# A change to a kernel

A Trainium2 kernel in Tile. Each change is traced through the code before it is run; then its result is given, and at the end why.

## The inputs

From the reference program:

~~~python
D_MODEL = 1024
BATCH = 1
SEQ = 256
DEPTH = 2
N_EVEN = (DEPTH + 1) // 2
N_ODD = DEPTH // 2
EPS = 1e-6
ROPE_THETA = 10000.0
D_FF = -(-(8 * D_MODEL) // (3 * 256)) * 256
CONV_WIDTH = D_MODEL // 2
POOL_WIDTH = D_MODEL - CONV_WIDTH
POOL_WINDOWS = (2, 4, 8, 16)
POOL_GROUP = POOL_WIDTH // len(POOL_WINDOWS)
SHORT_CONV_K = 3
EVEN_IN = 3 * CONV_WIDTH + POOL_WIDTH
HEAD_DIM = 64
NSA_WIDTH = D_MODEL // 2
NSA_HEADS = NSA_WIDTH // HEAD_DIM
NSA_KV_GROUPS = 2
GROUP_SIZE = NSA_HEADS // NSA_KV_GROUPS
KV_WIDTH = NSA_KV_GROUPS * HEAD_DIM
CMP_BLOCK = 32
CMP_STRIDE = 16
CMP_HIDDEN = 4 * HEAD_DIM
SEL_BLOCK = 64
N_SELECT = 8
WINDOW = 512
Q_BLOCK = 128
FORCE_SCORE = 1e4
NEG = -1e30
TINY = 1e-30
CONF_WIDTH = D_MODEL - NSA_WIDTH
CONF_K = 31
ODD_PARTS = (NSA_WIDTH, KV_WIDTH, KV_WIDTH, KV_WIDTH, KV_WIDTH, KV_WIDTH, KV_WIDTH,
             3 * NSA_HEADS, 2 * CONF_WIDTH)
ODD_IN = sum(ODD_PARTS)
DEPTH_2 = 1
W_BR = D_MODEL // 2
N_BRANCH = 3
MOBA_BLOCK = 256
def setup_inputs(seed=0):
    out = dict(first_inputs(seed))
    for name, value in second_inputs(seed + 1).items():
        if name != "x":
            out[name + "_2"] = value
    return out
def setup_inputs(seed=0):
    import zlib
    import numpy as np
    out = dict(_drawn_inputs(seed))
    spreads = {}
    factors = {'q_norm': 8.0,
     'k_norm': 8.0,
     'cmp_pos': 5.177,
     'conf_dw_b': 6.494,
     'conf_ln_g': 5.13,
     'conf_ln_b': 8.0,
     'ln_g_2': 8.0,
     'qk_g_2': 8.0,
     'sinks_2': 59.579,
     'rel_bias_2': 3.526}
    for name, (base, spread) in spreads.items():
        noise = np.random.default_rng([zlib.crc32(name.encode()), seed]).standard_normal(out[name].shape)
        drawn = base * np.exp(spread * noise) if base else spread * noise
        out[name] = jnp.asarray(drawn.astype(out[name].dtype))
    for name, factor in factors.items():
        out[name] = (out[name] * factor).astype(out[name].dtype)
    return out
~~~

## The kernel

This version passes the check below. Parts that the changes do not touch are left out, as marked.

~~~python
import math
from contextlib import ExitStack
import numpy as np
import concourse.bass as bass
import concourse.tile as tile
from concourse import mybir
from concourse._compat import with_exitstack
F32 = mybir.dt.float32
F32R = mybir.dt.float32r
AF = mybir.ActivationFunctionType
ALU = mybir.AluOpType
AX = mybir.AxisListType
PSUM = bass.MemoryType.PSUM
DRAM = bass.MemoryType.DRAM
P = 128
D = 1024
T = 256
KT = D // P
DFF = 2816
HD = 64
# ... lines 21 to 23 left out
NB = DFF // 256
# ... lines 25 to 27 left out
VEC = {}
_o = 0
for _n, _w in (("g_mix0", 8), ("g_ffn0", 8), ("g_mix1", 8), ("g_ffn1", 8), ("g_2", 8),
               ("conv_a", 12), ("pool_scale", 4), ("conf_dw", 124), ("conf_dw_b", 4),
               ("conf_ln_g", 4), ("conf_ln_b", 4), ("cmp_pos", 32), ("qk_g", 6)):
    VEC[_n] = (_o, _o + _w)
    _o += _w
NVEC = _o
# ... lines 36 to 40 left out
NROW = _o
def _chunks(w, cols):
    k, c = w.shape
# ... lines 44 to 46 left out
    return np.asarray(v).reshape(-1, P).T
def _bucket(dist):
    dist = np.maximum(dist, 0)
    ratio = np.log(np.maximum(dist, 1).astype(np.float32) / np.float32(16)) / np.float32(math.log(2048 / 16))
    large = np.minimum(16 + (ratio * np.float32(16)).astype(np.int32), 31)
    return np.where(dist < 16, dist, large)
# ... lines 53 to 62 stand in the diff
    cs = np.stack([np.cos(ang), np.sin(ang)], 1).astype(np.float32)
    c["rope"] = cs.reshape(2, P, 2, 32).transpose(1, 0, 2, 3).reshape(P, 128).copy()
    p = np.arange(P)[:, None]
    k = np.arange(T)[None, :]
    c["causal"] = np.where(k <= P + p, 0.0, BIG).astype(np.float32)
    n = np.arange(32)[None, None, :]
    pos = (np.arange(2)[None, :, None] * P + np.arange(P)[:, None, None])
    ok = (n < 15) & (16 * n + 31 <= pos)
    ok = np.concatenate([ok, ok], 2)
    c["cmp_add"] = np.where(ok, 0.0, BIG).astype(np.float32).reshape(P, 128)
    c["cmp_mul"] = ok.astype(np.float32).reshape(P, 128)
    dist = 255 - np.arange(LB)
    hot = np.zeros((33, 5, LB), np.float32)
# ... lines 76 to 78 left out
    for g, ok in enumerate(oks):
# ... lines 80 to 83 left out
def pack(x, norm_mix, norm_ffn, ffn_gate, ffn_up, ffn_down, w_in_even, conv_a, pool_w, pool_scale,
         w_out_even, w_in_odd, q_norm, k_norm, cmp_pos, cmp_w1, cmp_w2, conf_dw, conf_dw_b,
# ... lines 86 to 88 left out
    a["x"] = np.ascontiguousarray(x[0].T.reshape(KT, P, T).transpose(1, 0, 2).reshape(P, KT * T))
# ... lines 90 to 93 left out
    a["w_even_out"] = np.concatenate([w_out_even[0][512:], w_out_even[0][:512]]).reshape(KT, P, D)
# ... lines 95 to 102 left out
    kv = {n: wo[:, 512 + i * P:512 + (i + 1) * P] for i, n in enumerate(("kc", "vc", "ks", "vs", "kw", "vw"))}
# ... lines 104 to 116 left out
    qa, ka, va, ga, qb, kb, vb, gb, qc, kc, vc, gc, gl = (w2[:, off[i]:off[i + 1]] for i in range(13))
# ... lines 118 to 126 left out
    a["w_out2"] = w_out_2[0].reshape(KT, P, D)
    vec = {"g_mix0": _tiles(norm_mix[0]), "g_mix1": _tiles(norm_mix[1]),
           "g_ffn0": _tiles(norm_ffn[0]), "g_ffn1": _tiles(norm_ffn[1]), "g_2": _tiles(ln_g_2[0]),
# ... lines 130 to 134 left out
           "cmp_pos": cmp_pos[0].reshape(2, 16, P).transpose(2, 0, 1).reshape(P, 32),
           "qk_g": np.concatenate([qk_g_2[0].T, qk_g_2[0].T], 0)}
    a["vec"] = np.ascontiguousarray(np.concatenate([vec[n] for n in VEC], 1))
    cnt = np.stack([1.0 / np.minimum(np.arange(T) + 1, w) for w in WINDOWS]).astype(np.float32)
    a["cntinv"] = cnt.reshape(1, 4 * T)
    row = {"q_norm": q_norm[0], "k_norm": k_norm[0].reshape(-1), "sinks": sinks_2[0]}
    a["row"] = np.concatenate([row[n] for n in ROW])[None, :]
    a["relb"] = np.concatenate([rel_bias_2.T, np.ones((1, 40), np.float32)], 0)
    a.update(constants())
    a["odd_c"] = np.concatenate([a.pop(n) for n in ("rope", "cmp_add", "cmp_mul", "fold", "cmp_w2", "w_gt")], 1)
# ... lines 145 to 150 left out
LEAD = 4
FIRST = 2
LOADED = 4
WORDS_R = 21 * 1024
WORDS_F = 27 * 1024
UNIT = 32
ENGINES = ("pe", "act", "vec", "pool", "sp")
TASK_P = 3
DENSE_P = 5
# ... lines 160 to 166 stand in the diff
CMP_P = 2
LANES = (2, 2, 1, 2)
ATT_BANKS = 3
class Task:
    def __init__(self, gen, prio):
        self.gen, self.prio = gen, prio
        self.ready, self.eng = 0.0, None
        self.want = self.cond = None
        self.done = False
        self.last = self.out = None
class Need:
    def __init__(self, get, what=None):
        self.get, self.what = get, what
def after(*ts):
    return Need(lambda: (max((t.ready for t in ts), default=0.0), None) if all(t.done for t in ts) else None,
                [getattr(t.gen, "__name__", "") for t in ts])
# ... lines 183 to 186 left out
class Sched:
    def __init__(self):
        self.free = dict.fromkeys(ENGINES, 0.0)
        self.dma = 0.0
        self.cur_ready = self.event = 0.0
        self.tasks = []
        self.cur = None
    def spawn(self, gen, prio=None, ready=None):
        t = Task(gen, prio if prio is not None else (self.cur.prio if self.cur else TASK_P))
        c = self.cur
        if ready is not None:
            t.ready = ready
        elif c is not None:
            t.ready, t.eng = c.ready, c.eng
        self.tasks.append(t)
        self.step(t, None)
        return t
    def step(self, t, value):
        outer, self.cur = self.cur, t
# ... lines 206 to 220 left out
        self.cur = outer
# ... lines 222 to 262 left out
        self.free[e] = t.ready = s + cost
# ... lines 264 to 272 left out
        t.ready, t.eng, t.base = self.dma + latency, "dma", s
class Arena:
    def __init__(self, sched, tile, words):
        self.s, self.tile = sched, tile
        self.n = words // UNIT
        self.used = np.zeros(self.n, bool)
        self.rt = np.zeros(self.n)
        self.blocks = {}
    def __repr__(self):
        return f"<{self.tile.name} {UNIT * int((~self.used).sum())} {[UNIT * n for _, n in self.blocks.values()]}>"
    def get(self, shape, top=False):
        words = int(np.prod(shape))
        n = -(-words // UNIT)
        def get():
# ... lines 287 to 294 left out
            at = int(ok[i])
# ... lines 296 to 303 left out
    def release(self, ap, when):
        at, n = self.blocks.pop(ap.offset)
        self.used[at:at + n] = False
        self.rt[at:at + n] = when
class Banks:
    def __init__(self, tiles, quota):
        self.free = [(0.0, i) for i in range(len(tiles))]
        self.tiles, self.quota = tiles, quota
        self.kind = {}
# ... lines 313 to 334 left out
def _span(x):
    lo = x.offset % x.ap[0][0]
# ... lines 337 to 339 left out
class Engine:
    def __init__(self, sched, name, real):
        self.s, self.name, self.real = sched, name, real
# ... lines 343 to 357 left out
    return ap.tensor.name.startswith("bank")
class Pe(Engine):
    def matmul(self, o, lhsT, rhs, start, stop, tiled=False):
        n, m = size(rhs), size(lhsT)
        if rhs.dtype == F32R:
            c = max(n / 2400, 0.094 if m > 64 else 0.05) + 0.002
        elif tiled:
            c = n / 1200 + 0.02
        else:
            c = max(n / 600, 0.2 if m > 64 else 0.11) + 0.004
        self.s.op("pe", c, o, ())
        self.s.log("pe", self.real.matmul(o, lhsT=lhsT, rhs=rhs, start=start, stop=stop, skip_group_check=True))
    def transpose(self, o, x, ident):
        self.s.op("pe", x.shape[0] / 1200 + 0.002, o, ())
        self.s.log("pe", self.real.transpose(o, x, ident))
# ... lines 373 to 400 left out
    def c_memset(self, a, k):
        return 0.035 + size(a[0]) / 1200
class Sp(Engine):
    def dma_start(self, o, i, cost=None):
        n = int(np.prod(o.shape)) * 4
# ... lines 406 to 419 stand in the diff
    const = ctx.enter_context(tc.tile_pool(name="const", bufs=1))
    ps = ctx.enter_context(tc.tile_pool(name="ps", bufs=1, space=PSUM))
    dp = ctx.enter_context(tc.tile_pool(name="dp", bufs=1, space=DRAM))
    ctx.enter_context(tc.manual_schedule())
    S = Sched()
    spawn = S.spawn
    act, vec, pool = Act(S, "act", nc.scalar), Vec(S, "vec", nc.vector), Pool(S, "pool", nc.gpsimd)
    pe, sp = Pe(S, "pe", nc.tensor), Sp(S, "sp", nc.sync)
    eng = {"act": act, "vec": vec, "pool": pool}
    arena = {F32: Arena(S, const.tile([P, WORDS_F], F32, name="mem_f"), WORDS_F),
             F32R: Arena(S, const.tile([P, WORDS_R], F32R, name="mem_r"), WORDS_R)}
    banks = Banks([ps.tile([P, 512], F32, name=f"bank{i}") for i in range(8)], {"att": ATT_BANKS, "o": 2})
    def mem(*shape, dt=F32, top=False):
        return arena[dt].get(shape, top)
    def bank(kind=None):
        return banks.get(kind)
    def two(b):
        return b.rearrange("p (m t) -> p m t", m=2)
    def free(*aps):
        when = S.cur.ready
        for ap in aps:
            if psum(ap):
                banks.release(ap, when)
            else:
                arena[ap.dtype].release(ap, when)
    def bc(ap, shape):
        return ap.to_broadcast(shape)
    def f32(ap):
        return ap.bitcast(F32)
    def copy(e, o, i, scale=None):
        if e == "act":
            if scale is None:
# ... lines 452 to 454 left out
        elif scale is None:
            vec.tensor_copy(o, i)
        else:
            vec.tensor_scalar(o, i, scale, None, op0=ALU.mult)
    def mark(l):
        MODELT.append((l, dict(S.free)))
# ... lines 461 to 468 stand in the diff
        split_t, used_t = [], []
    st = Stream()
    def count(times, n):
# ... lines 472 to 478 stand in the diff
            yield "sp"
            parts = FIRST if n < 2 else 1
# ... lines 481 to 487 stand in the diff
        yield count(st.used_t, n + 1 - LEAD)
        yield count(st.split_t, n)
        wh = yield mem(HALF, dt=F32R)
        wl = yield mem(HALF, dt=F32R)
        parts = FIRST if n < 2 else 1
        w = HALF // parts
        st.wr[n] = [wh, wl, w, [None] * parts]
        def part(i):
            c = slice(i * w, (i + 1) * w)
            e = yield ("vec", "pool")
            eng[e].tensor_tensor(out=wl[:, c], in0=wf[:, c], in1=f32(wh[:, c]), op=ALU.subtract)
            st.wr[n][3][i] = S.cur.ready
        ts = []
        for i in range(parts):
            yield "act"
            if i == 0:
                st.split_t.append(S.start(S.cur, "act"))
            act.activation(wh[:, i * w:(i + 1) * w], wf[:, i * w:(i + 1) * w], AF.Copy)
            ts.append(spawn(part(i)))
        yield ts
        free(wf)
    class Half:
        def __init__(self, later=0):
            self.n = st.used + later
        def there(self, c0):
            def get():
                r = st.wr.get(self.n)
                if r is None or r[3][c0 // r[2]] is None:
                    return None
                return r[3][c0 // r[2]], None
# ... lines 518 to 529 stand in the diff
    def features_into(o, h, kts=KT, c0=0):
        for c in range(kts // 4):
            w = Half()
            for j in range(4):
                k = c0 + 4 * c + j
                yield w.there(j * 256)
                yield h.there(k)
                for m in range(2):
                    yield "pe"
                    mm3(o[:, m], w.at(j * 256 + m * P, P), h.at(k), k == 0 and m == 0, k == h.n - 1)
            w.spent()
    def features(h):
        b = yield bank()
        yield from features_into(two(b), h, h.n)
        return b
    def tokens(h):
        b = yield bank()
        o = two(b)
        for c in range(2):
            w = Half()
            for j in range(4):
                k = 4 * c + j
                yield w.there(j * 256)
                yield h.there(k)
                for t in range(2):
                    yield "pe"
                    mm3(o[:, t], h.at(k, slice(t * P, (t + 1) * P)), w.at(j * 256, 256), k == 0 and t == 0, k == KT - 1)
# ... lines 557 to 564 stand in the diff
            self.hi = yield mem(KT, T, dt=F32R, top=True)
            self.lo = yield mem(KT, T, dt=F32R, top=True)
            self.s = yield mem(2, T)
# ... lines 568 to 574 stand in the diff
            for k in (2 * j, 2 * j + 1):
                self.made[k] = spawn(self.parts(k), 0)
            self.sq.append(spawn(self.squares(j), 2))
# ... lines 578 to 583 stand in the diff
            vec.scalar_tensor_tensor(out=self.lo[:, k], in0=xT[:, k], scalar=vc(self.g, k),
                                     in1=f32(self.hi[:, k]), op0=ALU.mult, op1=ALU.subtract)
        def squares(self, j):
            xs = xT[:, 2 * j:2 * j + 2]
            if j == 0:
                yield "act"
                act.activation(self.s, xs, AF.Square)
            else:
# ... lines 592 to 596 left out
                pool.tensor_tensor(out=self.s, in0=self.s, in1=q, op=ALU.add)
                free(q)
        def stat(self):
            yield self.sq
            o = yield bank()
# ... lines 602 to 608 left out
            vec.tensor_scalar(ms, o[:, 0:2], 1.0 / D, EPS, op0=ALU.mult, op1=ALU.add)
# ... lines 610 to 613 left out
            yield "pe"
            for t in range(2):
                pe.transpose(o[:, t * P:(t + 1) * P], bc(self.rc[:, t:t + 1], [P, P]), ident)
            yield "act"
            act.activation(self.rb[:, 0], o[:, :T], AF.Copy)
            free(o, self.s)
# ... lines 620 to 625 stand in the diff
        yield "vec"
        vec.tensor_tensor(out=xT[:, 2 * n:2 * n + 2], in0=xT[:, 2 * n:2 * n + 2], in1=two(b), op=ALU.add)
        free(b)
        if nxt is not None:
            nxt.pair(n)
    def split2(hi, lo, x, scale=None):
        e = yield "act"
        act.activation(hi, x, AF.Copy, scale=1.0 if scale is None else scale)
        yield "vec"
        if scale is None:
            vec.tensor_tensor(out=lo, in0=x, in1=f32(hi), op=ALU.subtract)
        else:
            vec.scalar_tensor_tensor(out=lo, in0=x, scalar=scale, in1=f32(hi), op0=ALU.mult, op1=ALU.subtract)
    def operand(*bufs, made=None):
        return Operand([b[:, 0, k] for b in bufs for k in range(4)], [b[:, 1, k] for b in bufs for k in range(4)], made)
    def project_out(y, ks, then):
        acc = []
        for i, k in enumerate(ks[:-2]):
            w = Half()
            yield y.there(k)
            if i == 0:
                for _ in range(4):
                    acc.append((yield bank()))
            for m in range(8):
                yield w.there(m * P)
                yield "pe"
                mm3(two(acc[m // 2])[:, m % 2], w.at(m * P, P), y.at(k), i == 0 and m % 2 == 0, False)
            w.spent()
        ws = Half(), Half(1)
        for k in ks[-2:]:
            yield y.there(k)
        for n in range(4):
            for j, w in enumerate(ws):
                for m in (2 * n, 2 * n + 1):
                    yield w.there(m * P)
# ... lines 661 to 666 left out
    def ffn(nrm, nxt):
# ... lines 668 to 690 left out
        def down(blk):
            first, last = blk == 0, blk == NB - 1
# ... lines 693 to 719 left out
        for blk in range(NB):
# ... lines 721 to 733 left out
    def even(nrm, nxt):
# ... lines 735 to 743 left out
        def pooled(b, j):
# ... lines 745 to 751 left out
            cur, width = pt, 1
            res = {}
            for lev in range(1, 5):
# ... lines 755 to 759 left out
                lo = 2 * width - 1
# ... lines 761 to 765 left out
                cur, width = nx, 2 * width
# ... lines 767 to 844 left out
        vec.scalar_tensor_tensor(out=v, in0=ss, scalar=1.0 / HD, in1=bc(ec[:, :, None], [P, 2, nh]),
                                 op0=ALU.mult, op1=ALU.add)
# ... lines 847 to 850 left out
        vec.tensor_tensor(out=dst.rearrange("p t (h d) -> p t h d", h=nh), in0=b.rearrange("p t (h d) -> p t h d", h=nh),
                          in1=bc(r[:, :, :, None], [P, 2, nh, HD]), op=ALU.mult)
# ... lines 853 to 863 left out
    class Head:
        def __init__(self, hh, groups, sink=None, gate=None, prio=TASK_P):
            self.hh, self.groups, self.sink, self.gate = hh, groups, sink, gate
            self.pT = [None] * len(groups)
            self.prio = prio
            self.t = [None] * len(groups)
# ... lines 870 to 931 left out
    def values(o, pair, g, vs, left):
        while any(h.t[g] is None for h in pair):
            yield Need(lambda: (0.0, None) if all(h.t[g] is not None for h in pair) else None)
        yield [h.t[g] for h in pair]
        yield "pe"
        first, last = not left[0], left[1] == 1
        left[:] = True, left[1] - 1
        for kt in range(2):
            for hh, h in enumerate(pair):
                cols = slice(0, T) if kt == 0 else slice(P, T)
                src = h.pT[g][:, :T] if kt == 0 else h.pT[g][:, T:384]
# ... lines 943 to 945 left out
    def rope_tables(tabs, i, gain, scale):
        ct, st_ = (tabs[:, 2 * i + j].rearrange("p (t c d) -> p t c d", t=2, c=2) for j in range(2))
        cs = C["rope"].rearrange("p (t c d) -> p t c d", t=2, c=2)
        for hf in range(2):
# ... lines 950 to 954 left out
            vec.scalar_tensor_tensor(out=ct[:, :, hf], in0=cs[:, :, 0], scalar=scale, in1=g[hf],
# ... lines 956 to 958 left out
        return ct, st_
    def rotate(y, tabs, nh):
        ct, st_ = tabs
        w = yield mem(2, nh * HD)
# ... lines 963 to 970 left out
        for t in range(2):
            vec.tensor_tensor(out=y[:, t].rearrange("p (h e) -> p h e", h=nh),
                              in0=y[:, t].rearrange("p (h e) -> p h e", h=nh),
                              in1=bc(ct[:, t].rearrange("p c d -> p (c d)")[:, None, :], [P, nh, HD]), op=ALU.mult)
        vec.tensor_tensor(out=y, in0=y, in1=w, op=ALU.add)
        free(w)
    def gelu(dst, src, n):
        x = yield mem(n)
        t = yield mem(n)
        yield "act"
        act.activation(x, src, AF.Copy)
        act.activation(t, src, AF.Square)
        yield "vec"
        vec.tensor_scalar(t, t, 0.044715, 1.0, op0=ALU.mult, op1=ALU.add)
        vec.tensor_tensor(out=t, in0=t, in1=x, op=ALU.mult)
        yield "act"
        act.activation(t, t, AF.Tanh, scale=math.sqrt(2.0 / math.pi))
        yield "vec"
        vec.scalar_tensor_tensor(out=t, in0=t, scalar=1.0, in1=x, op0=ALU.add, op1=ALU.mult)
        yield "act"
# ... lines 991 to 1002 stand in the diff
        S2["tabm"] = tabs
        wt = yield mem(2, 192, dt=F32R)
        S2["gtw"] = wt
        S2["tabs"] = []
        for i, (gain, sc) in enumerate(((row("q_norm"), -0.125), (row("k_norm")[:, 0:64], 1.0),
                                        (row("k_norm")[:, 64:128], 1.0), (None, 1.0))):
            yield "vec"
            S2["tabs"].append(rope_tables(tabs, i, gain, sc))
        yield from split2(wt[:, 0], wt[:, 1], C["w_gt"])
    def odd(nrm, nxt):
        h = nrm.h
        yield S2["prep"]
        y_att = yield mem(2, 4, T, dt=F32R, top=True)
        y_conf = yield mem(2, 4, T, dt=F32R, top=True)
        tq, tks, tkw, tkc = S2["tabs"]
        M = {"made": [None] * 8}
        K = 31
        zc = yield mem(4, T, top=True)
        zp4 = yield mem(4, K - 1 + T, top=True)
        def conv(b, i):
            yield nrm.there()
            u = yield mem(2, T)
            yield "vec"
            vec.tensor_tensor(out=u, in0=two(b), in1=nrm.rb2, op=ALU.mult)
# ... lines 1027 to 1031 left out
            vec.scalar_tensor_tensor(out=zp[:, K - 1:], in0=u[:, 1], scalar=1.0, in1=u[:, 0], op0=ALU.add, op1=ALU.mult)
# ... lines 1033 to 1035 left out
            act.activation(z, zp[:, K - 1:], AF.Identity, scale=vc("conf_dw", 31 * i + 30), bias=vc("conf_dw_b", i))
# ... lines 1037 to 1039 left out
        def tap(e, i, k, o):
            src, w = zp4[:, i, k:k + T], vc("conf_dw", 31 * i + k)
# ... lines 1042 to 1049 left out
        def taps_pool(i, ks):
# ... lines 1051 to 1056 left out
            def add(t):
                yield "pool"
                pool.tensor_tensor(out=acc, in0=acc, in1=t, op=ALU.add)
                free(t)
# ... lines 1061 to 1077 left out
        def conformer(ts):
# ... lines 1079 to 1112 left out
            for t in range(2):
                pe.transpose(row2[:, t * P:(t + 1) * P], bc(rc[:, t:t + 1], [P, P]), ident)
            def channel(i):
# ... lines 1116 to 1120 left out
                if e == "act":
                    act.activation(z, z, AF.Identity, scale=vc("conf_ln_g", i), bias=vc("conf_ln_b", i))
                else:
                    vec.tensor_scalar(z, z, vc("conf_ln_g", i), vc("conf_ln_b", i), op0=ALU.mult, op1=ALU.add)
# ... lines 1125 to 1127 left out
                vec.scalar_tensor_tensor(out=z, in0=t, scalar=1.0, in1=z, op0=ALU.add, op1=ALU.mult)
                free(t)
                yield from split2(y_conf[:, 0, i], y_conf[:, 1, i], z, 0.5)
            M["made"][4:] = [spawn(channel(i), CONF_P + i / 16) for i in range(4)]
            yield M["made"][4:]
            free(zc, small, b2)
        def kv_tokens(b):
            yield nrm.there()
            kvc = yield mem(2, 2, P)
            o = two(b)
            for t in range(2):
                e = yield ("act", "vec")
                copy(e, kvc[:, t].rearrange("p a b -> p (a b)"), o[:, t], nrm.rc[:, t:t + 1])
            free(b)
            kc = yield mem(2, P)
            yield "vec"
            vec.tensor_copy(kc, kvc[:, :, 0])
# ... lines 1145 to 1199 stand in the diff
            free(b)
# ... lines 1201 to 1225 stand in the diff
            yield "act"
# ... lines 1227 to 1246 stand in the diff
            y = yield mem(2, 256)
            yield from heads_rstd(two(b), nrm.ec, 4, y)
            free(b)
            yield from rotate(y, tq, 4)
            yield from transposed(y, 2, qT[:, 2 * j:2 * j + 2])
            free(y)
        def k_heads(b):
            yield nrm.there()
            y = yield mem(2, 256)
            yield from heads_rstd(two(b), nrm.ec, 4, y)
            free(b)
            ts = [spawn(rotate(y[:, :, 128 * i:128 * i + 128], (tks, tkw)[i], 2)) for i in range(2)]
            yield ts
            yield from transposed(y, 2, kT)
            free(y)
        def v_heads(b):
            yield nrm.there()
            o = two(b)
# ... lines 1265 to 1268 left out
        def gates():
            gth, gtl = S2["gtw"][:, 0], S2["gtw"][:, 1]
            b = yield bank()
            for k in range(KT):
                c = slice(24 * k, 24 * k + 24)
                yield "pe"
                mm3(b[:24, :T], (gth[:, c], gtl[:, c]), h.at(k), k == 0, k == KT - 1)
# ... lines 1276 to 1279 left out
            o = two(b)
# ... lines 1281 to 1290 left out
        def cmp_probs(ts):
# ... lines 1292 to 1334 left out
            M["pcT"] = pcT
        def pair(i):
            need = ("k", "v", "g", "q0" if i < 2 else "q1")
            yield Need(lambda: (0.0, None) if all(n in done for n in need) else None)
            yield [done[n] for n in need]
            if i >= LANES[0]:
                yield Need(lambda: (0.0, None) if i - LANES[0] in ran else None)
                yield ran[i - LANES[0]]
            ob = yield bank("o")
            o = ob[:, :T]
            pv, left = [], [False, 3]
            for w in range(2):
                hs = [Head(hh, [(qT[:, i], kT[:, w], C["causal"])],
                           gate=gt[:, :, (hh * 4 + i) * 3 + 1 + w], prio=S.cur.prio) for hh in range(2)]
                hts = [spawn(hd.run()) for hd in hs]
                vs = [lambda kt, c0=w * 128 + hh * HD: V[:, kt, c0:c0 + HD] for hh in range(2)]
                pv.append(spawn(values(o, hs, 0, vs, left)))
# ... lines 1352 to 1356 left out
            pr = slice((i % 2) * 64, (i % 2) * 64 + 64)
            yield "pe"
            pe.matmul(o, lhsT=M["vblk"][pr], rhs=M["pcT"][pr, i // 2], start=False, stop=True)
            yield from split2(y_att[:, 0, i], y_att[:, 1, i], o)
            free(ob)
        kT = yield mem(2, T)
        V = yield mem(2, T)
        qT = yield mem(4, T)
        gt = yield mem(2, 24)
# ... lines 1366 to 1372 stand in the diff
        def later():
# ... lines 1374 to 1380 stand in the diff
        M["made"][:4] = [spawn(pair(i), TASK_P + i / 16) for i in range(4)]
        lt = spawn(later(), TASK_P)
        ct = []
        call = spawn(cmp_all(), CMP_P)
        for c in ODD_SEQ:
# ... lines 1386 to 1396 stand in the diff
        yield done["g"]
        nrm.end()
        yield from nxt.begin()
        y = operand(y_att, y_conf, made=M["made"])
        yield from project_out(y, ODD_OUT, lambda b, n: residual(b, n, nxt))
        free(y_att, y_conf, qT, kT, V, gt, M["vblk"], M["pcT"], M["kcT"], S2["consts"], S2["tabm"], S2["gtw"])
        nrm.close()
    def bias_tables():
        d = dp.tile([40, 32, LB], F32, name="bias_d")
        hots = yield mem(5, LB)
        yield "sp"
        sp.dma_start(hots[:33], A["hot"].rearrange("p (g d) -> p g d", g=5))
        ts = []
        for g in range(5):
            b = yield bank()
            yield "pe"
            pe.matmul(b[:8, :LB], lhsT=C["relb"][:, 8 * g:8 * g + 8], rhs=hots[:33, g], start=True, stop=True)
# ... lines 1414 to 1417 left out
            yield "sp"
            sp.dma_start(d[8 * g:8 * g + 8], bc(t[:8], [8, 32, LB]), cost=1.5)
# ... lines 1420 to 1423 left out
    def bias_load(h0, step_):
        b = yield mem(2, T)
        yield "sp"
        src = S2["bias"][:, :, :]
        for a in range(4):
            sp.dma_start(b[32 * a:32 * a + 32], bass.AP(
                tensor=src.tensor, offset=src.offset + h0 * 32 * LB + 127 - 32 * a,
                ap=[[LB - 1, 32], [32 * LB * step_, 2], [1, T]]), cost=0.4)
        return b
    def second(nrm):
# ... lines 1434 to 1456 left out
        def project(gi):
# ... lines 1458 to 1460 left out
            ts = []
# ... lines 1462 to 1469 left out
        def project_c():
# ... lines 1471 to 1473 left out
            ts = []
# ... lines 1475 to 1482 left out
        def silu_gate():
# ... lines 1484 to 1497 left out
            ts = []
# ... lines 1499 to 1502 left out
        def heads(bt, groups, sgt, biases, deps, lanes, shared=False, sinks=False):
            sg, st_ = sgt
            made = [None] * 4
# ... lines 1506 to 1515 left out
            def pair(i):
# ... lines 1517 to 1525 left out
                for hh in range(2):
                    hd = hh * 4 + i if shared else 2 * i + hh
# ... lines 1528 to 1546 left out
            def whole():
# ... lines 1548 to 1605 left out
        for g in range(3):
            x_, d_ = yield from project(2)
            gb.append(x_)
# ... lines 1609 to 1619 left out
        y = operand(*fin, made=[m for m in mg[2] for _ in range(2)])
        ot = out.rearrange("p (k t) -> p k t", k=KT)
        def store(b, n):
            yield from residual(b, n, None)
            yield "sp"
            sp.dma_start(ot[:, 2 * n:2 * n + 2], xT[:, 2 * n:2 * n + 2])
        yield from project_out(y, range(KT), store)
    for i in range(8):
        plan(A["w_even"][i])
    seq.extend(A["w_even_out"][k] for k in range(KT))
    def plan_ffn(l):
        for b in range(NB):
            plan(A[f"gate{l}"][b])
            plan(A[f"up{l}"][b])
            if b:
                plan(A[f"down{l}"][b - 1])
        plan(A[f"down{l}"][NB - 1])
# ... lines 1637 to 1646 stand in the diff
        for c in range(4):
            plan(A["w_in2"][33 + 4 * i + c])
            seq.append(A["w_br"][4 * i + c])
    for c in list(range(6)) + [27, 28] + list(range(6, 24)) + [29, 30, 24, 25, 26, 31, 32]:
        plan(A["w_in2"][c])
    plan_branch(0)
    plan_branch(1)
    plan_branch(2)
    seq.extend(A["w_out2"][k] for k in range(KT))
    C = {}
    vecs = const.tile([P, NVEC], F32, name="vecs")
    xT = const.tile([P, KT, T], F32, name="xT")
    ident = const.tile([P, P], F32, name="ident")
    C["row"] = const.tile([P, NROW], F32, name="rows")
    C["causal"] = const.tile([P, T], F32, name="causal")
    C["relb"] = const.tile([33, 40], F32, name="relb")
    ones_c = const.tile([P, 1], F32, name="ones_c")
    half = const.tile([P, 8], F32, name="half")
    warm = const.tile([P, 1], F32, name="warm")
    def vc(n, i=None):
        a, b = VEC[n]
        return vecs[:, a:b] if i is None else vecs[:, a + i:a + i + 1]
# ... lines 1669 to 1675 stand in the diff
        vec.memset(half, -0.5)
        mark("even")
        act.activation(warm, ones_c, AF.Copy)
        yield from n0.begin()
        def first(j):
            yield Need(lambda: (0.0, None) if st.issued > j else None)
            yield "sp"
            if j == 0:
                sp.dma_start(vecs, A["vec"])
            sp.dma_start(xT[:, 2 * j:2 * j + 2], A["x"][:, 512 * j:512 * j + 512].rearrange("p (k t) -> p k t", k=2))
            n0.pair(j)
        spawn(loader(), 1, 0.0)
        for j in range(4):
            spawn(first(j), 0, 0.0)
        def consts():
            yield Need(lambda: (0.0, None) if len(n0.sq) == 4 else None)
            yield "sp"
            sp.dma_start(ident, A["ident"])
            sp.dma_start(C["row"], A["row"].to_broadcast([P, NROW]))
            sp.dma_start(C["causal"], A["causal"])
            sp.dma_start(C["relb"], A["relb"])
        spawn(consts(), 2, 0.0)
        yield from even(n0, nf0)
# ... lines 1699 to 1701 left out
        yield from ffn(nf0, n1)
        mark("odd")
        yield from odd(n1, nf1)
        mark("ffn1")
        yield from ffn(nf1, n2)
        mark("second")
        yield S2["tabt"]
        yield from second(n2)
# ... lines 1710 to 1731 left out
~~~

## The check

Each version is built for the chip and then run in the instruction-level simulator with its race detector on. The run must end, and the outputs must be finite and agree with the reference within bounds. A version can fail by a data race, a semaphore race, a deadlock, NaN or inf, wrong values, a read of memory that it has not written, or a refusal by the build. The simulator fills memory that was never written with NaN and refuses most reads of bytes that still belong to an earlier tile. Tile gives a tile its slot at its first write; tiles of one tag take their slots in the order in which the code first writes them, while other ready work may be reordered; a deadlock over slots is found when the kernel is built.

## Change 1, to the kernel above

~~~diff
--- before.py
+++ after.py
@@ -53,10 +53,10 @@
 def constants():
     c = {}
     c["ident"] = np.eye(P, dtype=np.float32)
-    fold = np.zeros((P, P), np.float32)
+    fold = np.zeros((P, 2 * P), np.float32)
     for r in range(P):
         for q in range(P):
-            fold[r, q] = 1.0 if r % 64 == q % 64 else 0.0
+            fold[r, r // 64 * P + q] = 1.0 if r % 64 == q % 64 else 0.0
     c["fold"] = fold
     inv = (1.0 / (np.float32(10000.0) ** (np.arange(0, HD, 2, dtype=np.float32) / np.float32(HD)))).astype(np.float32)
     ang = np.arange(T, dtype=np.float32)[:, None] * inv[None, :]
@@ -160,7 +160,8 @@
 FILL_P = 9
 TAPS_P = 2.5
 POOL_TAPS = (12, 12, 12, 12)
-ODD_SEQ = ('q0', 'c0', 'k', 'c3', 'q1', 'g', 'kv', 'c1', 'c2', 'v', 'h0', 'h1')
+ODD_SEQ = ('q0', 'c0', 'k', 'c3', 'q1', 'g', 'kv', 'c1', 'c2', 'v', 'h')
+PLAIN = ()
 ODD_W = {"kv": 0, "q0": 1, "q1": 2, "k": 3, "v": 4, "c0": 5, "c1": 6, "c2": 7, "c3": 8}
 ODD_OUT = (4, 5, 6, 7, 0, 1, 2, 3)
 CONF_P = 3
@@ -406,14 +407,14 @@
         self.s.transfer(n / 360e3 if cost is None else cost)
         self.real.dma_start(o, i)
 class Operand:
-    def __init__(self, hi, lo, made):
-        self.hi, self.lo, self.made = hi, lo, made
+    def __init__(self, hi, lo, made, x=None):
+        self.hi, self.lo, self.made, self.x = hi, lo, made, x
         self.n = len(hi)
     def there(self, k):
         m = self.made
         return Need(lambda: (m[k].ready, None) if m[k] is not None and m[k].done else None, "operand")
     def at(self, k, s=slice(None)):
-        return self.hi[k][:, s], self.lo[k][:, s]
+        return self.hi[k][:, s], self.lo[k][:, s], self.x and self.x[k][:, s]
 @with_exitstack
 def block_kernel(ctx: ExitStack, tc: tile.TileContext, A, out):
     nc = tc.nc
@@ -461,8 +462,12 @@
         MARKS.append((l, nc.vector.memset(half[:, 0:1], -0.5).ins.name))
     HALF = 1024
     seq = []
-    def plan(src):
-        seq.extend(src[:, i * HALF:(i + 1) * HALF] for i in range(2))
+    plain = set()
+    def plan(src, whole=False):
+        for i in range(src.shape[1] // HALF):
+            if whole:
+                plain.add(len(seq))
+            seq.append(src[:, i * HALF:(i + 1) * HALF])
     class Stream:
         used = issued = 0
         wr = {}
@@ -472,7 +477,7 @@
         return Need(lambda: None if len(times) < n else ((times[n - 1] if n > 0 else 0.0), None))
     def loader():
         for n in range(len(seq)):
-            yield count(st.split_t, n + 1 - LOADED)
+            yield count(st.split_t, n + 1 - LOADED) if n not in plain else count(st.used_t, n - 1 - LEAD)
             if 0 < n < 4:
                 yield Need(lambda: (0.0, None) if len(n0.sq) > n - 1 else None)
             wf = yield mem(HALF)
@@ -481,7 +486,11 @@
             w = HALF // parts
             for i in range(parts):
                 sp.dma_start(wf[:, i * w:(i + 1) * w], seq[n][:, i * w:(i + 1) * w], cost=1.46 / parts)
-            spawn(splitter(n, wf), lambda n=n: (0, 2, 4, 8)[min(max(n - st.used, 0), 3)])
+            if n in plain:
+                st.wr[n] = [wf, None, HALF, [S.cur.ready]]
+                st.split_t.append(S.free["sp"])
+            else:
+                spawn(splitter(n, wf), lambda n=n: (0, 2, 4, 8)[min(max(n - st.used, 0), 3)])
             S.cur.ready, S.cur.eng = S.free["sp"], "sp"
             st.issued += 1
     def splitter(n, wf):
@@ -518,12 +527,18 @@
             return Need(get, "weights")
         def at(self, c0, w):
             wh, wl = st.wr[self.n][:2]
-            return wh[:, c0:c0 + w], wl[:, c0:c0 + w]
+            return wh[:, c0:c0 + w], None if self.n in plain else wl[:, c0:c0 + w]
         def spent(self):
-            free(*st.wr.pop(self.n)[:2])
+            wh, wl = st.wr.pop(self.n)[:2]
+            free(wh)
+            if wl is not None:
+                free(wl)
             st.used += 1
             st.used_t.append(S.cur.ready)
     def mm3(o, a, b, first, last):
+        if a[1] is None or b[1] is None:
+            pe.matmul(o, lhsT=a[-1] if a[1] is not None else a[0], rhs=b[-1] if b[1] is not None else b[0], start=first, stop=last)
+            return
         pe.matmul(o, lhsT=a[0], rhs=b[0], start=first, stop=False)
         pe.matmul(o, lhsT=a[1], rhs=b[0], start=False, stop=False)
         pe.matmul(o, lhsT=a[0], rhs=b[1], start=False, stop=last)
@@ -557,8 +572,8 @@
             w.spent()
         return b
     class Norm:
-        def __init__(self, g):
-            self.g = g
+        def __init__(self, g, whole=False):
+            self.g, self.whole = g, whole
             self.sq = []
             self.made = [None] * KT
         def begin(self):
@@ -568,7 +583,10 @@
             self.cols = yield mem(6)
             self.rb = yield mem(1, T)
             self.t = None
-            self.h = Operand([self.hi[:, k] for k in range(KT)], [self.lo[:, k] for k in range(KT)], self.made)
+            if self.whole:
+                self.x = yield mem(KT, T, top=True)
+            self.h = Operand([self.hi[:, k] for k in range(KT)], [self.lo[:, k] for k in range(KT)], self.made,
+                             [self.x[:, k] for k in range(KT)] if self.whole else None)
         def there(self):
             return Need(lambda: (self.t.ready, None) if self.t and self.t.done else None, "norm")
         def pair(self, j):
@@ -578,6 +596,11 @@
             if j == 3:
                 self.t = spawn(self.stat(), 1)
         def parts(self, k):
+            if self.whole:
+                yield "vec"
+                vec.tensor_scalar(self.x[:, k], xT[:, k], vc(self.g, k), None, op0=ALU.mult)
+                yield from split2(self.hi[:, k], self.lo[:, k], self.x[:, k])
+                return
             yield "act"
             act.activation(self.hi[:, k], xT[:, k], AF.Copy, scale=vc(self.g, k))
             yield "vec"
@@ -620,6 +643,8 @@
             self.rb2 = bc(self.rb, [P, 2, T])
         def end(self):
             free(self.hi, self.lo)
+            if self.whole:
+                free(self.x)
         def close(self):
             free(self.cols, self.rb)
     def residual(b, n, nxt):
@@ -991,12 +1016,12 @@
         act.activation(dst, t, AF.Copy, scale=0.5)
         free(x, t)
     def odd_prep():
-        consts = yield mem(960)
+        consts = yield mem(1088)
         S2["consts"] = consts
         yield "sp"
         sp.dma_start(consts, A["odd_c"])
         c0 = 0
-        for n, w in (("rope", 128), ("cmp_add", 128), ("cmp_mul", 128), ("fold", P), ("cmp_w2", 256), ("w_gt", 192)):
+        for n, w in (("rope", 128), ("cmp_add", 128), ("cmp_mul", 128), ("fold", 2 * P), ("cmp_w2", 256), ("w_gt", 192)):
             C[n] = consts[:, c0:c0 + w]
             c0 += w
         tabs = yield mem(8, P)
@@ -1145,55 +1170,52 @@
             def flat(i):
                 if i == 0:
                     yield from rotate(kc, tkc, 2)
-                fh = yield mem(16, P, dt=F32R)
                 ff = yield mem(16, 64)
                 yield "pool"
                 pool.memset(ff, 0.0)
                 tok = kc if i == 0 else kvc[:, :, 1]
+                tb = yield bank()
+                yield "pe"
                 for g in range(2):
-                    to = yield bank()
-                    yield "pe"
                     for t in range(2):
                         for q in range(2):
-                            pe.matmul(to[q * HD:(q + 1) * HD, t * P:(t + 1) * P],
-                                      lhsT=tok[:, t, g * HD:(g + 1) * HD], rhs=ident, start=True, stop=True, tiled=True)
-                    yield "vec"
-                    for par in range(2):
-                        pp = slice(par * HD, par * HD + HD)
-                        a, _ = VEC["cmp_pos"]
-                        tv = to[pp, :T].rearrange("p (n jj r) -> p n jj r", jj=8, r=2)
-                        for jh in range(2):
-                            src = tv[:, jh:jh + 15, :, par].rearrange("p n jj -> p jj n")
-                            pos = vecs[pp, a + i * 16 + jh * 8:a + i * 16 + jh * 8 + 8]
-                            vec.tensor_tensor(out=ff[pp, jh * 8:jh * 8 + 8, g * 32:g * 32 + 15], in0=src,
+                            pe.matmul(tb[q * HD:(q + 1) * HD, g * T + t * P:g * T + (t + 1) * P],
+                                      lhsT=tok[:, t, g * HD:(g + 1) * HD], rhs=ident, start=g == 0 and t == 0,
+                                      stop=True, tiled=True)
+                for par in range(2):
+                    pp = slice(par * HD, par * HD + HD)
+                    a, _ = VEC["cmp_pos"]
+                    tv = tb[pp].rearrange("p (g n jj r) -> p g n jj r", g=2, jj=8, r=2)
+                    fv = ff[pp].rearrange("p j (g n) -> p g j n", g=2)
+                    for jh in range(2):
+                        pos = vecs[pp, a + i * 16 + jh * 8:a + i * 16 + jh * 8 + 8]
+                        yield "vec"
+                        for g in range(2):
+                            vec.tensor_tensor(out=fv[:, g, jh * 8:jh * 8 + 8, 0:15],
+                                              in0=tv[:, g, jh:jh + 15, :, par].rearrange("p n jj -> p jj n"),
                                               in1=bc(pos[:, :, None], [HD, 8, 15]), op=ALU.add)
-                    free(to)
-                for c in range(2):
-                    s = slice(8 * c, 8 * c + 8)
-                    yield from split2(fh[:, s, :64], fh[:, s, 64:], ff[:, s])
-                free(ff)
-                M["fh", i], M["fht", i] = fh, S.cur.ready
-            ts = [spawn(flat(i)) for i in range(2)]
-            yield ts
+                free(tb)
+                M["ff", i] = ff
+            yield [spawn(flat(i)) for i in range(2)]
             free(kc, kvc)
-        def hidden(i):
-            yield Need(lambda: (M["fht", i], None) if ("fh", i) in M else None)
-            fh = M["fh", i]
+        def hidden():
+            yield kvt[0]
             b = yield bank()
             for c in range(4):
-                w = Half()
+                ws = Half(), Half(1)
                 for k in range(4):
                     jj = 4 * c + k
-                    f = fh[:, jj]
-                    yield w.there(k * 256)
-                    wh, wl = w.at(k * 256, 256)
+                    for w in ws:
+                        yield w.there(k * 256)
                     yield "pe"
-                    pe.matmul(b[:, :256], lhsT=f, rhs=wh, start=jj == 0, stop=False)
-                    pe.matmul(b[0:64, :256], lhsT=f[:, :64], rhs=wl, start=False, stop=jj == 15)
-                w.spent()
-            free(fh)
+                    for i, w in enumerate(ws):
+                        pe.matmul(b[i * HD:(i + 1) * HD, :256], lhsT=M["ff", i][:, jj], rhs=w.at(k * 256, 256)[0],
+                                  start=jj == 0, stop=jj == 15, tiled=True)
+                for w in ws:
+                    w.spent()
+            free(M["ff", 0], M["ff", 1])
             return b
-        def compressed(b, i):
+        def compressed(b):
             hd = yield mem(256)
             e = yield ("vec", "act")
             copy(e, hd, b[:, :256])
@@ -1201,25 +1223,31 @@
             b = yield bank()
             yield "pe"
             for m in range(2):
-                pe.matmul(b[:, m * P:(m + 1) * P], lhsT=hd[:, m * P:(m + 1) * P], rhs=C["fold"], start=True, stop=True)
-            g = yield mem(2, P)
-            yield from gelu(g.rearrange("p a b -> p (a b)"), b[:, :256], 256)
+                pe.matmul(two(b)[:, m], lhsT=hd[:, m * P:(m + 1) * P], rhs=C["fold"], start=m == 0, stop=True)
+            g = yield mem(2, 2, P)
+            yield from gelu(g.rearrange("p a b c -> p (a b c)"), b, 512)
+            free(b, hd)
+            b = yield bank()
             yield "pe"
-            for m in range(2):
-                pe.matmul(b[:, 256:256 + HD], lhsT=g[:, m], rhs=C["cmp_w2"][:, (2 * i + m) * HD:(2 * i + m + 1) * HD],
-                          start=m == 0, stop=m == 1)
-            free(hd, g)
-            co = b[:, 256:256 + HD]
+            for i in range(2):
+                for m in range(2):
+                    pe.matmul(b[:, i * HD:(i + 1) * HD], lhsT=g[:, m, i],
+                              rhs=C["cmp_w2"][:, (2 * i + m) * HD:(2 * i + m + 1) * HD],
+                              start=m == 0 and i == 0, stop=m == 1)
+            free(g)
+            co = b[:, 0:HD]
+            def values_block():
+                blk = M["vblk"] = yield mem(P)
+                yield "pool"
+                pool.memset(blk, 0.0)
+                yield "vec"
+                for q in range(4):
+                    vec.tensor_copy(blk[32 * q:32 * q + 32, 64 * (q % 2):64 * (q % 2) + 64],
+                                    b[32 * q:32 * q + 32, HD:2 * HD])
+            vt = spawn(values_block())
             blk = yield mem(P)
             yield "pool"
             pool.memset(blk, 0.0)
-            if i == 1:
-                yield "vec"
-                for q in range(4):
-                    vec.tensor_copy(blk[32 * q:32 * q + 32, 64 * (q % 2):64 * (q % 2) + 64], co[32 * q:32 * q + 32])
-                M["vblk"] = blk
-                free(b)
-                return
             sq = yield mem(HD)
             kn = yield mem(HD)
             ss = yield mem(1)
@@ -1227,20 +1255,23 @@
             act.activation(sq, co, AF.Square)
             yield "vec"
             vec.tensor_reduce(ss, sq, axis=AX.X, op=ALU.add)
+            yield "vec"
             vec.tensor_scalar(ss, ss, 1.0 / HD, EPS, op0=ALU.mult, op1=ALU.add)
             yield "pool"
             pool.tensor_tensor(out=ss, in0=ss, in1=half[:, 0:1], op=ALU.pow)
             yield "vec"
             vec.scalar_tensor_tensor(out=kn, in0=co, scalar=ss, in1=row("k_norm")[:, 128:192],
                                      op0=ALU.mult, op1=ALU.mult)
+            yield "vec"
             for g2 in range(2):
                 vec.tensor_copy(blk[32 * g2:32 * g2 + 32, 64 * g2:64 * g2 + 64], kn[32 * g2:32 * g2 + 32])
             yield "pe"
-            pe.transpose(b[:, :64], blk[:64], ident[:64, :64])
+            pe.transpose(b[:, P:P + 64], blk[:64], ident[:64, :64])
             kcT = yield mem(64)
             yield "vec"
-            vec.tensor_copy(kcT, b[:, :64])
+            vec.tensor_copy(kcT, b[:, P:P + 64])
             M["kcT"] = kcT
+            yield vt
             free(b, sq, kn, ss, blk)
         def q_heads(b, j):
             yield nrm.there()
@@ -1366,7 +1397,7 @@
         yield "pool"
         pool.memset(zp4[:, :, :K - 1], 0.0)
         cs = {}
-        done, hid = {}, {}
+        done, kvt = {}, []
         jobs = {"kv": kv_tokens, "q0": lambda b: q_heads(b, 0), "q1": lambda b: q_heads(b, 1), "k": k_heads,
                 "v": v_heads}
         cmp_, ran = Task(None, 0), {}
@@ -1374,7 +1405,7 @@
             yield Need(lambda: (0.0, None) if len(cs) == 4 else None)
             spawn(conformer([cs[f"c{i}"] for i in range(4)]), CONF_P)
         def cmp_all():
-            yield Need(lambda: (0.0, None) if len(ct) == 2 and "q0" in done and "q1" in done and "g" in done else None)
+            yield Need(lambda: (0.0, None) if ct and "q0" in done and "q1" in done and "g" in done else None)
             yield from cmp_probs(ct + [done["q0"], done["q1"], done["g"]])
             cmp_.done = True
             cmp_.ready = S.cur.ready
@@ -1386,11 +1417,13 @@
             if c in jobs:
                 b = yield from tokens(h)
                 done[c] = spawn(jobs[c](b), TASK_P)
+                if c == "kv":
+                    kvt.append(done[c])
             elif c == "g":
                 done[c] = spawn(gates(), TASK_P)
-            elif c[0] == "h":
-                b = yield from hidden(int(c[1]))
-                ct.append(spawn(compressed(b, int(c[1])), CMP_P))
+            elif c == "h":
+                b = yield from hidden()
+                ct.append(spawn(compressed(b), CMP_P))
             else:
                 b = yield from features(h)
                 cs[c] = spawn(conv(b, int(c[1])), TASK_P)
@@ -1637,10 +1670,11 @@
     plan_ffn(0)
     for c in ODD_SEQ:
         if c in ODD_W:
-            plan(A["w_odd"][ODD_W[c]])
-        elif c[0] == "h":
-            for i in range(2):
-                plan(A["cmp_w1"][2 * int(c[1]) + i])
+            plan(A["w_odd"][ODD_W[c]], c in PLAIN)
+        elif c == "h":
+            for j in range(4):
+                for i in range(2):
+                    plan(A["cmp_w1"][2 * i + j // 2][:, (j % 2) * HALF:(j % 2 + 1) * HALF], True)
     seq.extend(A["w_odd_out"][k] for k in ODD_OUT)
     plan_ffn(1)
     def plan_branch(i):
@@ -1669,7 +1703,7 @@
     def row(n):
         a, b = ROW[n]
         return C["row"][:, a:b]
-    n0, nf0, n1, nf1, n2 = (Norm(g) for g in ("g_mix0", "g_ffn0", "g_mix1", "g_ffn1", "g_2"))
+    n0, nf0, n1, nf1, n2 = (Norm(g, g == "g_mix1") for g in ("g_mix0", "g_ffn0", "g_mix1", "g_ffn1", "g_2"))
     def main():
         yield "vec"
         vec.memset(ones_c, 1.0)
~~~

### Trace

1. Hunks in order.
- `fold` grows from [128,128] to [128,256]; row r writes columns `r//64*128 + q`.
- `ODD_SEQ` merges h0 and h1 into `h`; `PLAIN = ()`.
- `Operand` gains `x`; `at` returns three items.
- `plan` records plain chunk indices; `loader` waits on `used_t` for them and publishes the F32 `wf` without a splitter.
- `Half.at` gives None as the low part; `spent` frees one or two buffers; `mm3` gains a single-matmul path.
- `Norm(whole)` allocates `self.x` [8,256] F32 on top, writes it in `parts`, frees it in `end`; only n1 is whole.
- `consts` goes from 960 to 1088 words.
- `flat` uses one bank `tb` for both groups, drops `fh` and publishes `ff`.
- `hidden` accumulates k and v in the two partition halves of one bank.
- `compressed` handles both; new task `values_block`; the transpose moves to columns 128..191.
- `kvt`, `cmp_all`, dispatch and the `cmp_w1` plan follow.

2. Constants. 128+128+128+256+256+192 = 1088, equal to `mem(1088)`. `odd_c` is concatenated from the same names in the same order, so it widens with `fold`. Closed.

3. `mm3`. With `PLAIN` empty, only `cmp_w1` chunks are plain, and `hidden` reads them through `pe.matmul` directly. Every `mm3` call sees `a[1]` and `b[1]` set and indexes only 0 and 1. `self.x and ...` yields None or a slice. The new branch never runs.

4. Whole norm. `self.x[:, k]` = xT·g in F32 on VectorE, then `split2` writes hi (F32R) and lo = x − hi, the same values as before up to one rounding. `made[k]` completes after `split2`. `self.x` is freed in `nrm.end()`, after all `h.there(k)` have been met.

5. Chunk order. `plan(src, True)` on a [128,1024] slice appends one chunk. The order is j=0: `cmp_w1[0][:, :1024]`, `cmp_w1[2][:, :1024]`; j=1: the upper halves; j=2: blocks 1 and 3; j=3: their upper halves. The old i-th stream was block 2i half 0, half 1, block 2i+1 half 0, half 1, so chunk c of i is block 2i + c//2, half c%2. `Half(), Half(1)` at trip c take n0+2c (k) and n0+2c+1 (v). The two agree. `there`: `c0 // 1024` = 0 for k·256 ≤ 768, index 0 of the one-element list.

6. Loader counts. Does the build-time scheduler stall? A plain chunk n needs `used ≥ n−5`. With `used` = n0, chunks n0 and n0+1 are allowed, in fact up to n0+5. Entering n0 requires n0−5 spent, while splitter(m) requires `used ≥ m−3`. Plain appends to `split_t` may therefore arrive before earlier splitters append, so the count runs ahead. `split_t` only paces; data readiness rests on `st.wr`, and a higher count unblocks more. After the plain run, chunk n0+8 needs `split_t ≥ n0+5`, and all plain chunks append at issue. Earlier splitters append once `used` advances. No cycle on these counts.

7. Arena space. The F32 arena holds 27648 words. New: `self.x` 2048 words from `n1.begin()` to `nrm.end()`, 128 in consts, `ff` 2×1024 held until `hidden` ends, up to six plain `wf` of 1024 against about four staged before. Held for much of the layer, among others: consts 1088, tabs 1024, zc 1024, zp4 1152, kT 512, V 512, qT 1024, gt 64, x 2048, about 8450. Six `wf` and two `ff` bring it to about 16600. `hidden` frees two chunks each trip, so blocked requests drain. The peak in `ffn` and the allocator body are left out, so the full total cannot be formed.

8. `flat` matmuls. Output: partitions q·64..q·64+63, columns g·256 + t·128. `start` is true for g=0, t=0 at both q=0 and q=1. The Trainium skill, PSUM — Partial Sum Buffer, states that a first matmul clears the written-bits of the whole bank only on the quadrants it writes, and that a later matmul overwrites where the bit is clear. q=0 clears quadrants 0-1, q=1 clears 2-3. Trips (g0,t1) columns 128-255, (g1,t0) 256-383, (g1,t1) 384-511 each hit clear bits once and overwrite. All 512 columns are written. Both operands span 128 partitions, so these are column tiles, not row tiles.

9. `flat` reads. `tv`: 2·16·8·2 = 512. `tv[:, g, jh:jh+15, :, par]` reaches n = 15 at most, token 16n+2jj+par. `fv[:, g, jh*8:jh*8+8, 0:15]` addresses j and column g·32+n, as the old `ff[pp, ..., g*32:g*32+15]`. One PSUM input, one SBUF input on the same `pp`. The remaining columns come from the `memset`. `free(tb)` follows the last read.

10. `hidden`. `yield kvt[0]`: `kv` precedes `h` in `ODD_SEQ`, and `kv_tokens` ends after both `flat` tasks set `M["ff", i]`. lhsT `ff[:, jj]` is [128,64] F32, rhs `wf` [128,256] F32, so dtypes match. jj=0: i=0 starts quadrants 0-1, i=1 starts quadrants 2-3, leaving the first group's bits intact; the same page calls groups in different quadrants independent. jj=7 and jj=15 accumulate. `b[:, :256]` is fully written: rows 0-63 k, rows 64-127 v.

11. Fold. Output m is hdᵀ·fold, [128,256], in columns m·256; m=0 starts all four quadrants, m=1 overwrites. Column q<128 takes hd row q%64 (k), column 128+q takes row 64+q%64 (v). The old fold summed hi and lo rows; now each half is whole and merely duplicated. Layout (m, i, q) matches `g` [2,2,128] and `g[:, m, i]`. `gelu` reads all 512 written columns.

12. Second layer. i=0,m=0 starts, columns 0-63; m=1 adds; i=1,m=0 overwrites columns 64-127 on clear bits; m=1 adds. Between `free(b, hd)` and the new `bank()` nothing is held, so no hold-and-wait on banks arises.

13. Shared bank. `values_block` reads `b[:, 64:128]` on VectorE, ScalarE squares `b[:, 0:64]`, TensorE transposes into 128..191. The PSUM page warns that any two engines on one bank and quadrant collide. All are accesses to one tile `bank{i}` under Tile, which serializes same-bank pairs of two engines within a tensor. The transpose clears bits only, and its columns are disjoint from both reads. `yield vt` precedes `free(b)`. `M["vblk"]` is set at allocation, but `compressed` ends after `vt`, and `cmp_probs` takes `ct`; the lines of `pair` that wait before reading it are left out. `blk[:64]` is zeroed, then filled.

14. `cmp_all` now needs a non-empty `ct`, which gets one task. Met after `h`.

15. Weighing. No fault follows from the printed lines. The riskiest new access is the interleaved accumulation in `hidden`, closed by `start=jj == 0` on outputs `b[i*HD:(i+1)*HD]` in separate quadrants. The open risk is F32 arena pressure at build time, possible but not shown. The version is expected to pass.

Verdict before the run: it passes the check (chance of passing: 80 in 100).

### Result

The version passed the check.

## Why change 1 passed

A near version failed with a data race:

~~~text
PsumBankConflict: PSUM bank conflict (core 0): PE WRITE(bank7_74) and the earlier PE WRITE(bank7_74) both use PSUM bank 7, partitions 0-31, and nothing orders them: the earlier instruction is PE instruction #2775 and engine PE is only synchronized with PE instructions through #2773. PSUM collision: two Tensor Engine matmuls from different row tiles (stationary operands at SBUF partitions 0 and 64, tiling mode 64x128) write the same PSUM bank quadrant (partitions 0-127 and 0-127) without ordering. The PE array runs different row tiles of one tiling mode concurrently; on trn2 this is NRT error 1004 (PSUM_COLLISION) at 4 or more fp32 columns per matmul and silently wrong sums at 1-2 columns.
[cut]
~~~

From that version to this one:

~~~diff
--- before.py
+++ after.py
@@ -54,8 +54,8 @@
     c = {}
     c["ident"] = np.eye(P, dtype=np.float32)
-    fold = np.zeros((P, P), np.float32)
+    fold = np.zeros((P, 2 * P), np.float32)
     for r in range(P):
         for q in range(P):
-            fold[r, q] = 1.0 if r % 64 == q % 64 else 0.0
+            fold[r, r // 64 * P + q] = 1.0 if r % 64 == q % 64 else 0.0
     c["fold"] = fold
     inv = (1.0 / (np.float32(10000.0) ** (np.arange(0, HD, 2, dtype=np.float32) / np.float32(HD)))).astype(np.float32)
@@ -1017,10 +1017,10 @@
         free(x, t)
     def odd_prep():
-        consts = yield mem(960)
+        consts = yield mem(1088)
         S2["consts"] = consts
         yield "sp"
         sp.dma_start(consts, A["odd_c"])
         c0 = 0
-        for n, w in (("rope", 128), ("cmp_add", 128), ("cmp_mul", 128), ("fold", P), ("cmp_w2", 256), ("w_gt", 192)):
+        for n, w in (("rope", 128), ("cmp_add", 128), ("cmp_mul", 128), ("fold", 2 * P), ("cmp_w2", 256), ("w_gt", 192)):
             C[n] = consts[:, c0:c0 + w]
             c0 += w
@@ -1222,11 +1222,7 @@
             free(b)
             b = yield bank()
-            o = b.rearrange("p (m i r) -> p m i r", m=2, i=2)
             yield "pe"
             for m in range(2):
-                for i in range(2):
-                    r = slice(i * HD, (i + 1) * HD)
-                    pe.matmul(o[:, m, i], lhsT=hd[r, m * P:(m + 1) * P], rhs=C["fold"][r], start=m == 0 and i == 0,
-                              stop=True)
+                pe.matmul(two(b)[:, m], lhsT=hd[:, m * P:(m + 1) * P], rhs=C["fold"], start=m == 0, stop=True)
             g = yield mem(2, 2, P)
             yield from gelu(g.rearrange("p a b c -> p (a b c)"), b, 512)
~~~

The easiest place to break was the fold in `compressed`, which must separate the k rows (0-63) and v rows (64-127) of `hd` inside one bank. The line that keeps it right is `pe.matmul(two(b)[:, m], lhsT=hd[:, m * P:(m + 1) * P], rhs=C["fold"], start=m == 0, stop=True)`. Its operands span all 128 partitions, so there is a single row tile. The zeros left by `fold[r, r // 64 * P + q]` in the [128,256] constant do the separation, and `mem(1088)` holds the extra 128 words.

The near version sliced `lhsT=hd[r, ...]` and `rhs=C["fold"][r]` with `r` starting at 0 and 64. Each was a 64x128 stationary operand writing 128 columns on partitions 0-127 of the same bank. The message reports stationary operands at partitions 0 and 64, mode 64x128, bank 7, and PE instruction #2775 unordered. It does not name source lines, so the pair is likely i=0 and i=1 of one m.

The deciding rule is in the message and in the Trainium skill, PSUM — Partial Sum Buffer, and they agree: different row tiles of one tiling mode may not write one bank and quadrant unordered. The `tiled=True` matmuls in `flat` (so marked before the change too) and `hidden` are column tiles on disjoint quadrants, which that page allows. Chip behaviour: not run.

The trace in hindsight. Steps 8, 10 and 11 decided it: full-height operands, separate quadrants and a correct fold layout. Step 11 never asked the row-tile question of the fold, and step 15 named `hidden` as riskiest, whereas the near version broke in the fold. One statement is false: step 12, "nothing is held"; `g`, 512 F32 words, stays until `free(g)`, though no bank is held. The sums recount: 1088, 8448, 16640 of 27648. Steps 6, 7 and 13 rested partly on left-out lines (scheduler, allocator, waits in `pair`). The pass settles arena space, loader progress and the `vblk` ordering in the simulator.

To carry over. When a change merges two streams into one PSUM bank, check each matmul's operand start partition. Slices at different row tiles of one tiling mode writing the same bank and quadrant need ordering or separate banks; a full-height matmul against a zero-blocked constant avoids the pair.
